# A change to a kernel

A Trainium2 kernel in raw Bass. Each change is traced through the code before it is run; then its result is given, and at the end why.

## The inputs

From the reference program:

~~~python
D_MODEL = 1024
BATCH = 1
SEQ = 256
DEPTH = 2
PLE_DIM = 256
D_FF = 2816
POOL_WINDOWS = (2, 4, 8, 16)
POOL_GROUP = D_MODEL // 8
POOL_WIDTH = len(POOL_WINDOWS) * POOL_GROUP
SGU_HEADS = 4
SGU_HEAD_DIM = D_MODEL // 8
SGU_WIDTH = SGU_HEADS * SGU_HEAD_DIM
CHUNK = 128
CONV_WIDTH = D_MODEL // 2
CONV_KERNEL = 31
N_BRANCH = 3
OFF_POOL = 0
OFF_U = OFF_POOL + POOL_WIDTH
OFF_V = OFF_U + SGU_WIDTH
OFF_GLU_A = OFF_V + SGU_WIDTH
OFF_GLU_B = OFF_GLU_A + CONV_WIDTH
OFF_GATES = OFF_GLU_B + CONV_WIDTH
IN_COLS = OFF_GATES + N_BRANCH * D_MODEL
EPS = 1e-6
kernel_name = "hybrid_pool_sgu_conformer_gated_trunk"
_drawn_inputs = setup_inputs
def setup_inputs(seed: int = 0) -> dict:
    key = jax.random.key(seed)
    ks = iter(jax.random.split(key, 40))
    L = DEPTH
    def w(shape, fan_in):
        return jax.random.normal(next(ks), shape, jnp.float32) * (fan_in ** -0.5)
    def gain(shape):
        return 1.0 + 0.05 * jax.random.normal(next(ks), shape, jnp.float32)
    def bias(shape):
        return 0.02 * jax.random.normal(next(ks), shape, jnp.float32)
    return {
        "x": jax.random.normal(next(ks), (BATCH, SEQ, D_MODEL), jnp.float32),
        "p": jax.random.normal(next(ks), (DEPTH, BATCH, SEQ, PLE_DIM), jnp.float32),
        "ffn1_pre_g": gain((L, D_MODEL)),
        "ffn1_w_gate": w((L, D_MODEL, D_FF), D_MODEL),
        "ffn1_w_up": w((L, D_MODEL, D_FF), D_MODEL),
        "ffn1_w_down": w((L, D_FF, D_MODEL), D_FF),
        "ffn1_post_g": gain((L, D_MODEL)),
        "mix_pre_g": gain((L, D_MODEL)),
        "w_in": w((L, D_MODEL, IN_COLS), D_MODEL),
        "pool_w": w((L, len(POOL_WINDOWS), POOL_GROUP, POOL_GROUP), POOL_GROUP),
        "pool_scale": gain((L, POOL_WIDTH)),
        "w_pool_out": w((L, POOL_WIDTH, D_MODEL), POOL_WIDTH),
        "sgu_ln_g": gain((L, SGU_WIDTH)),
        "sgu_ln_b": bias((L, SGU_WIDTH)),
        "sgu_w_s": w((L, SGU_HEADS, CHUNK, CHUNK), CHUNK),
        "sgu_b_s": 1.0 + 0.1 * jax.random.normal(next(ks), (L, SGU_HEADS, CHUNK), jnp.float32),
        "w_sgu_out": w((L, SGU_WIDTH, D_MODEL), SGU_WIDTH),
        "conv_dw_k": w((L, CONV_KERNEL, 1, CONV_WIDTH), CONV_KERNEL),
        "conv_dw_b": bias((L, CONV_WIDTH)),
        "conv_ln_g": gain((L, CONV_WIDTH)),
        "conv_ln_b": bias((L, CONV_WIDTH)),
        "w_conv_out": w((L, CONV_WIDTH, D_MODEL), CONV_WIDTH),
        "w_out": w((L, D_MODEL, D_MODEL), D_MODEL),
        "mix_post_g": gain((L, D_MODEL)),
        "ffn2_pre_g": gain((L, D_MODEL)),
        "ffn2_w_gate": w((L, D_MODEL, D_FF), D_MODEL),
        "ffn2_w_up": w((L, D_MODEL, D_FF), D_MODEL),
        "ffn2_w_down": w((L, D_FF, D_MODEL), D_FF),
        "ffn2_post_g": gain((L, D_MODEL)),
        "ple_w_proj": w((L, PLE_DIM, D_MODEL), PLE_DIM),
        "ple_pre_g": gain((L, D_MODEL)),
        "ple_w_gate": w((L, D_MODEL, D_MODEL), D_MODEL),
        "ple_post_g": gain((L, D_MODEL)),
    }
def setup_inputs(seed=0):
    import zlib
    import numpy as np
    out = dict(_drawn_inputs(seed))
    spreads = {}
    factors = {'sgu_ln_g': 4.472,
     'sgu_ln_b': 8.0,
     'conv_dw_b': 3.565,
     'conv_ln_g': 2.745,
     'conv_ln_b': 8.0,
     'ffn2_post_g': 3.133,
     'ple_pre_g': 4.16}
    for name, (base, spread) in spreads.items():
        noise = np.random.default_rng([zlib.crc32(name.encode()), seed]).standard_normal(out[name].shape)
        drawn = base * np.exp(spread * noise) if base else spread * noise
        out[name] = __import__('jax').numpy.asarray(drawn.astype(out[name].dtype))
    for name, factor in factors.items():
        out[name] = (out[name] * factor).astype(out[name].dtype)
    return out
~~~

## The kernel

This version passes the check below. Parts that the changes do not touch are left out, as marked.

~~~python
from contextlib import ExitStack
import concourse.bass as bass
from concourse import mybir
ALU = mybir.AluOpType
ACT = mybir.ActivationFunctionType
F32 = mybir.dt.float32
F32R = mybir.dt.float32r
P = 128
EPS = 1e-6
RING = 3
UNIT = 2048
BANK = 512
POOL_WINDOWS = (2, 4, 8, 16)
def hybrid_trunk(nc, A, out):
    DEPTH, D, F = A["ffn1_w_gate"].shape
    SEQ = A["x"].shape[1]
    TT = SEQ // P
    KD = D // P
    FC = 2 * P
    NCH = F // FC
    GR = len(POOL_WINDOWS)
    WB = A["w_pool_out"].shape[1]
    CB = WB // P
# ... lines 24 to 36 left out
    U_OUT = [[n + 5, n + 6], [n + 15, n + 16], [n + 17, n + 18]]
    U_WOUT = n + 19
    U_FFN2 = U_WOUT + 4
    U_EMB = U_FFN2 + FFN_UNITS
    U_PLEG = U_EMB + 1
    UNITS = U_PLEG + 5
# ... lines 43 to 46 left out
    with ExitStack() as ctx:
        def sb(name, shape, dt=F32):
            return ctx.enter_context(nc.sbuf_tensor(name, [P] + shape, dt))
# ... lines 50 to 56 left out
        def at(name, l, k, by=1):
            return l * (per_layer[name] * by) + k * by
        raw = sb("raw", [RING, UNIT])
        w_hi = sb("w_hi", [RING, UNIT], F32R)
        w_lo = sb("w_lo", [RING, UNIT], F32R)
        h = sb("h", [TT, D])
        xs = sb("xs", [TT, D])
        nt_hi = sb("nt_hi", [KD, SEQ], F32R)
        nt_lo = sb("nt_lo", [KD, SEQ], F32R)
# ... lines 66 to 72 left out
        acc = sb("acc", [CB, SEQ])
        gates = sb("gates", [KD, SEQ])
        merged = sb("merged", [KD, SEQ])
        y_hi = sb("y_hi", [3, CB, SEQ], F32R)
        y_lo = sb("y_lo", [3, CB, SEQ], F32R)
        u = sb("u", [CB, SEQ])
        ctmp = sb("ctmp", [CB, SEQ])
# ... lines 80 to 84 left out
        pt_hi = sb("pt_hi", [2, SEQ], F32R)
        pt_lo = sb("pt_lo", [2, SEQ], F32R)
# ... lines 87 to 102 left out
        NV = len(VECS)
        vec4 = sb("vec4", [NV, CB])
        tap = sb("tap", [TAPS, CB])
        vec_rows = u[:, 0, 0:P]
        tap_rows = u[:, 1, 0:P]
        ws = ctmp[:, 0:2, :].rearrange("p c (h s) -> p (c h) s", h=2)
        p_in = ctmp[:, 2:4, :]
        pooled = merged[:, 0:CB, :]
# ... lines 111 to 114 left out
        def gate_of(b, k):
            if b == 0:
                return gates[:, 4 * k:4 * k + 4, :]
            return (sum_a, sum_b)[k] if b == 1 else xs[:, k, :].rearrange("p (c n) -> p c n", c=CB)
        vf = xs[:, 0, :].rearrange("p (t n) -> p t n", t=TT)
        junk = gates[:, :, :].rearrange("p k n -> p (k n)").rearrange("p (t n) -> p t n", t=TT)
        us = xs[:, 0, :].rearrange("p (c n) -> p c n", c=CB)
        s1 = xs[:, 1, :].rearrange("p (c n) -> p c n", c=CB)
        half_sum = [ctmp[:, 0, :], ctmp[:, 1, :]]
        v_hi = y_hi[:, 2, :, :].rearrange("p c n -> p (c n)").rearrange("p (t n) -> p t n", t=TT)
        v_lo = y_lo[:, 2, :, :].rearrange("p c n -> p (c n)").rearrange("p (t n) -> p t n", t=TT)
        ge = merged[:, :, :].rearrange("p k n -> p (k n)").rearrange("p (t n) -> p t n", t=TT)
        ps = ctx.enter_context(nc.psum_tensor("ps", [P, 8, BANK], F32))
        def pair(b):
            return ps[:, b, :].rearrange("p (c n) -> p c n", c=2)
# ... lines 130 to 133 left out
        def quads(s, t, b):
            bank = 2 + b if t == 1 else b if s == 3 else 4 + b
            return ps[:, bank, :].rearrange("p (k n) -> p k n", k=4)
        def half(b):
# ... lines 138 to 143 stand in the diff
            if c == NCH - 1:
                return y_hi[:, 0, 0:2, :], y_lo[:, 0, 0:2, :]
            return act_hi[:, c % 2, :, :], act_lo[:, c % 2, :, :]
        landed = [sem(f"landed{s}", UNITS // RING) for s in range(RING)]
        for name, per in {
            "w_hi_ready": UNITS, "w_lo_ready": UNITS, "unit_done": UNITS,
            "h_ready": 16, "ssq_ready": 32, "ms_ready": 16, "rstd_ready": 16, "xn_ready": 16,
            "xt_done": 16, "nt_hi_ready": 16, "nt_lo_ready": 16, "pre_gain_landed": 4, "row_gained": 16, "tile0_done": 4,
# ... lines 152 to 157 left out
            "pooled_hi": 1, "pooled_lo": 1, "v_gelu": 2, "v_stats": 2, "v_ready": 1,
            "v_ms": 2, "v_rstd": 2, "v_hi_ready": 1, "v_lo_ready": 1,
            "u_gelu": 2, "yp_hi": 4, "yp_lo": 4, "act_turned": 4, "half_lo_ready": 3,
# ... lines 161 to 168 stand in the diff
            "sp_waited": 0, "pool_waited": 0, "dve_waited": 0, "pe_waited": 0,
        }.items():
            sem(name, per)
        S = sems
# ... lines 173 to 180 left out
        def landing(n):
            return n % RING, n // RING + 1
# ... lines 183 to 186 left out
        def _(sp):
            def load(src, l, n, first=False, wait=None):
                s = n % RING
                if not first:
                    sp.wait_ge(S["w_lo_ready"], at("w_lo_ready", l, n - 2) if wait is None else wait)
                    after(sp, "sp_waited")
                k = src.shape[1]
                dst = raw[:, s, 0:k * src.shape[2]].rearrange("p (k n) -> p k n", k=k)
# ... lines 195 to 201 left out
            def ffn(l, f, base):
# ... lines 203 to 209 left out
                with sp.Fori(0, (NCH - 5) // 2) as i:
                    for k in range(2):
                        n = base + 5 + 3 * k
                        lo = at("w_lo_ready", l, n - 2) + i * 6
# ... lines 214 to 271 left out
        def _(pool):
# ... lines 273 to 280 left out
            for j in range(16):
                last = g.memset(inv[:, GR - 1, j:j + 1], 1.0 / (j + 1))
            last.then_inc(S["inv_ready"], 1)
# ... lines 284 to 332 left out
            with pool.Fori(0, DEPTH) as l:
# ... lines 334 to 345 left out
                g.tensor_tensor(crs[:, :], cvar[:, :], minus_half[:, :].broadcast_to([P, TT]), ALU.pow
                                ).then_inc(S["crstd_ready"], 1)
# ... lines 348 to 365 left out
        def _(act):
            sc = nc.scalar
            def split(l, n, ud=None, ld=None):
                s, k = landing(n)
                act.wait_ge(S[landed[s]], at(landed[s], l, k, 16) if ld is None else ld)
                if ud is not False:
                    act.wait_ge(S["unit_done"], at("unit_done", l, n - 2) if ud is None else ud)
                w = width(n)
                sc.activation(w_hi[:, s, 0:w], raw[:, s, 0:w], ACT.Copy).then_inc(S["w_hi_ready"], 1)
# ... lines 375 to 385 left out
            def rows_hi(l, s, t):
                for b in range(2):
                    act.wait_ge(S["xt_done"], at("xt_done", l, 4 * s + 2 * t + b + 1))
                    sc.activation(nt_hi[:, 4 * b:4 * b + 4, t * P:(t + 1) * P], quads(s, t, b), ACT.Copy
                                  ).then_inc(S["nt_hi_ready"], 1)
            def boundary(l, q, a):
# ... lines 392 to 394 left out
                rows_hi(l, q + 1, 0)
# ... lines 396 to 400 left out
                rows_hi(l, q + 1, 1)
                if q == 0:
                    split(l, a + 5)
            def sigmoid_gate(l, c, par, n_done):
                act.wait_ge(S["unit_done"], n_done)
                sc.activation(sg[:, par, :, :], pair(gate_bank(par)), ACT.Sigmoid).then_inc(S["sg_ready"], 1)
            def chunk_hi(c, prod_val, free_val):
# ... lines 408 to 410 left out
                sc.activation(chunk_parts(c)[0], prod[:, c % 2, :, :], ACT.Copy).then_inc(S["act_hi_ready"], 1)
            def ffn(l, f, base):
# ... lines 413 to 424 left out
                for c in range(2):
# ... lines 426 to 428 left out
                    if f == 0 and c == 0:
                        for k, (dst, b) in enumerate(((wst_hi[:, :, :], 1), (pt_hi[:, :, :], 2))):
                            act.wait_ge(S["prep_done"], at("prep_done", l, k + 1))
                            src = ps[:, b, :].rearrange("p (c n) -> p c n", c=dst.shape[1])
                            sc.activation(dst, src, ACT.Copy).then_inc(S["prep_hi"], 1)
                    split(l, n + 4)
                    act.wait_ge(S["act_turned"], at("act_turned", l, 2 * f + c + 1))
                    sc.activation(act_hi[:, c, :, :], pair(gate_bank(c)), ACT.Copy).then_inc(S["act_hi_ready"], 1)
# ... lines 437 to 443 left out
                n = base + 3 * NCH - 10
                chunk(NCH - 3, n, freed=at("unit_done", l, n))
                down(n + 2)
# ... lines 447 to 458 stand in the diff
            with act.Fori(0, DEPTH) as l:
                ffn(l, 0, U_FFN1)
                split(l, U_V + 3)
                act.wait_ge(S["unit_done"], at("unit_done", l, U_V + 2))
                for t in range(TT):
                    sc.activation(vf[:, t, :], ps[:, 4 + t, :], ACT.Gelu).then_inc(S["v_gelu"], 1)
                split(l, U_V + 4)
                for i in range(2):
                    split(l, U_GLU + 2 * i + 3)
                    act.wait_ge(S["unit_done"], at("unit_done", l, U_GLU + 2 * i + 2))
                    sc.activation(ctmp[:, 2 * i:2 * i + 2, :], pair(2 * i + 1), ACT.Sigmoid
# ... lines 470 to 472 left out
                    for c in range(2 * i, 2 * i + 2):
                        sc.activation(acc[:, c, :], xg[:, c, 0:SEQ], ACT.Identity, bias=vec4[:, 1, c:c + 1],
                                      scale=tap[:, 0, c:c + 1]).then_inc(S["conv_begun"], 1)
                for i in range(2):
                    act.wait_ge(S["unit_done"], at("unit_done", l, U_POOL + i + 1))
                    sc.activation(pooled[:, 2 * i:2 * i + 2, :], pair(6 + i), ACT.Copy).then_inc(S["px_ready"], 1)
                    split(l, U_POOL + i + 3)
                for i in range(2):
                    act.wait_ge(S["unit_done"], at("unit_done", l, U_U + i + 1))
                    sc.activation(u[:, 2 * i:2 * i + 2, :], pair(i), ACT.Gelu).then_inc(S["u_gelu"], 1)
                    split(l, U_U + i + 3)
                    if i == 0:
                        act.wait_ge(S["pooled_ready"], at("pooled_ready", l, 1))
                        sc.activation(pl_hi, pooled, ACT.Copy).then_inc(S["pooled_hi"], 1)
                    else:
                        act.wait_ge(S["v_ready"], at("v_ready", l, 1))
                        sc.activation(v_hi, vf, ACT.Copy).then_inc(S["v_hi_ready"], 1)
                for b in range(3):
                    for k, n in enumerate(U_GATE[b]):
# ... lines 492 to 496 left out
                        if b == 2 and k == 3:
                            act.wait_ge(S["centred"], at("centred", l, 1))
                            sc.activation(ctmp[:, :, :], acc[:, :, :], ACT.Square).then_inc(S["csq_ready"], 1)
                        sc.activation(gate_of(b, k // 2)[:, 2 * (k % 2):2 * (k % 2) + 2, :],
                                      pair(6 + k % 2), ACT.Sigmoid).then_inc(S["gate_sig"], 1)
                        split(l, n + 3)
                        if n == U_PW - 1:
                            act.wait_ge(S["unit_done"], at("unit_done", l, U_PW + 1))
                            for i in range(GR):
                                sc.activation(y_hi[:, 0, i, :], pair(2 + i // 2)[:, i % 2, :], ACT.Copy,
                                              scale=vec4[:, 0, i:i + 1]).then_inc(S["yp_hi"], 1)
                            split(l, U_PW + 3)
                        if b == 1 and k == 1:
                            act.wait_ge(S["us_ready"], at("us_ready", l, 1))
                            sc.activation(y_hi[:, 1, :, :], us, ACT.Copy).then_inc(S["us_hi"], 1)
# ... lines 512 to 530 stand in the diff
                    split(l, n + 3)
                boundary(l, 1, U_WOUT + 1)
                ffn(l, 1, U_FFN2)
                split(l, U_EMB + 3)
                for k in range(2):
                    split(l, U_PLEG + k + 3)
                def gate_sigmoid(t):
                    if t == 0:
                        act.wait_ge(S["tile0_done"], at("tile0_done", l, 4))
                    else:
                        act.wait_ge(S["unit_done"], at("unit_done", l, UNITS))
                    for b in range(2):
                        sc.activation(ge[:, t, half(b)], ps[:, 2 * t + b, :], ACT.Sigmoid).then_inc(S["ple_sig"], 1)
# ... lines 544 to 546 left out
                        square(NORM_OUT[3], t, b, ge[:, t, half(b)])
                gate_sigmoid(0)
                with act.If(DEPTH - 1 - l):
                    square_ge(0)
# ... lines 551 to 558 stand in the diff
                    rows_hi(l + 1, 0, 1)
                with act.Else():
                    square_ge(0)
                    gate_sigmoid(1)
                    square_ge(1)
        @block.vector
        def _(dve):
            v = nc.vector
            def split(l, n, hi=None):
                s, w = n % RING, width(n)
                dve.wait_ge(S["w_hi_ready"], at("w_hi_ready", l, n + 1) if hi is None else hi)
                v.tensor_tensor(w_lo[:, s, 0:w], raw[:, s, 0:w], w_hi[:, s, 0:w].bitcast(F32), ALU.subtract
                                ).then_inc(S["w_lo_ready"], 1)
            def scale_rows(l, s, t, val, gain_landed=True):
                e = NORM_IN[s]
                dve.wait_ge(S["rstd_ready"], val)
                if t == 0 and gain_landed:
                    dve.wait_ge(S["pre_gain_landed"], at("pre_gain_landed", l, s, 16))
                for b in range(2):
                    v.scalar_tensor_tensor(xs[:, t, half(b)], h[:, t, half(b)], rs[:, e, t:t + 1],
                                           pre_gain[:, half(b)], ALU.mult, ALU.mult).then_inc(S["xn_ready"], 1)
            def rows_lo(l, s, t, halves=(0, 1)):
                for b in halves:
                    dve.wait_ge(S["nt_hi_ready"], at("nt_hi_ready", l, 4 * s + 2 * t + b + 1))
# ... lines 583 to 594 stand in the diff
                if t == 0:
                    dve.wait_ge(S[f"gain_landed{slot}"], at(f"gain_landed{slot}", l, count, 16))
                for b in range(2):
                    dve.wait_ge(S["ssq_ready"], half_sums(l, q, k, b))
                    v.scalar_tensor_tensor(xs[:, t, half(b)], source[:, half(b)], weight, gain[:, slot, half(b)],
                                           ALU.mult, ALU.mult).then_inc(S["row_gained"], 1)
            def add_rows(l, q, t, val):
# ... lines 602 to 604 left out
                for b in range(2):
                    v.scalar_tensor_tensor(h[:, t, half(b)], xs[:, t, half(b)], rs[:, e, t:t + 1],
                                           h[:, t, half(b)], ALU.mult, ALU.add).then_inc(S["h_ready"], 1)
            def boundary(l, q, a, weight):
                gain_rows(l, q, 0, 1, weight, rows(0))
                add_rows(l, q, 0, sums("rstd_ready", l, q, 1))
                scale_rows(l, q + 1, 0, sums("rstd_ready", l, q, 2))
                if q < 2:
                    first_lo(l, q + 1, a + 3)
                else:
                    split(l, a + 3)
                    rows_lo(l, 3, 0)
# ... lines 617 to 621 left out
                scale_rows(l, q + 1, 1, sums("rstd_ready", l, q, 4))
                rows_lo(l, q + 1, 1)
                if q == 0:
                    split(l, a + 5)
            def ffn(l, f, base):
                c0 = NCH * f
                def prepare():
                    dve.wait_ge(S["vecs_turned"], at("vecs_turned", l, 1))
                    v.tensor_copy(vec4[:, :, :], ps[:, 0, 0:NV * CB].rearrange("p (a c) -> p a c", a=NV)
                                  ).then_inc(S["vecs_ready"], 1)
                    v.tensor_copy(tap[:, :, :], ps[:, 0, P:P + TAPS * CB].rearrange("p (a c) -> p a c", c=CB)
                                  ).then_inc(S["vecs_ready"], 1)
                    for k, (hi, lo, b) in enumerate(((wst_hi, wst_lo, 1), (pt_hi, pt_lo, 2))):
                        dve.wait_ge(S["prep_hi"], at("prep_hi", l, k + 1))
                        src = ps[:, b, :].rearrange("p (c n) -> p c n", c=hi.shape[1])
                        v.tensor_tensor(lo[:, :, :], src, hi[:, :, :].bitcast(F32), ALU.subtract
                                        ).then_inc(S["prep_lo"], 1)
                def chunk(c, n, off=0, coff=0):
                    par = c % 2
                    dve.wait_ge(S["sg_ready"], at("sg_ready", l, c0 + c + 1) + coff)
                    v.tensor_tensor(sg[:, par, :, :], sg[:, par, :, :], pair(gate_bank(par)), ALU.mult
                                    ).then_inc(S["gate_read"], 1)
                    split(l, n + 3, hi=at("w_hi_ready", l, n + 4) + off)
                    dve.wait_ge(S["unit_done"], at("unit_done", l, n + 2) + off)
                    dve.wait_ge(S["gate_read"], at("gate_read", l, c0 + c + 1) + coff)
                    v.tensor_tensor(prod[:, par, :, :], sg[:, par, :, :], pair(up_bank(par)), ALU.mult
# ... lines 648 to 650 left out
                    split(l, n + 4, hi=at("w_hi_ready", l, n + 5) + off)
# ... lines 652 to 654 left out
                    v.tensor_tensor(lo, whole, hi.bitcast(F32), ALU.subtract).then_inc(S["act_lo_ready"], 1)
# ... lines 656 to 658 left out
                with dve.Fori(0, (NCH - 5) // 2) as i:
                    for k in range(2):
                        n = base + 5 + 3 * k
                        chunk(2 + k, n, off=i * 6, coff=i * 2)
                        split(l, n + 5, hi=at("w_hi_ready", l, n + 6) + i * 6)
# ... lines 664 to 669 left out
            v.memset(xg[:, :, 0:PAD], 0.0)
            dve.wait_ge(S["inv_ready"], 1)
            for gi in range(GR - 1):
# ... lines 673 to 681 stand in the diff
            with dve.Fori(0, DEPTH) as l:
                ffn(l, 0, U_FFN1)
                jobs = [(j, c + i) for c in range(0, CB, 2) for j in range(1, TAPS) for i in range(2)]
                total = len(jobs)
                def convolve(count):
                    if not jobs:
                        return
                    for _ in range(min(count, len(jobs))):
                        j, c = jobs.pop(0)
                        src = xg[:, c, j:j + SEQ]
# ... lines 692 to 695 left out
                        ins = v.scalar_tensor_tensor(acc[:, c, :], src, tap[:, j, c:c + 1], acc[:, c, :],
                                                     ALU.mult, ALU.add)
# ... lines 698 to 702 left out
                def steps_done():
                    dve.wait_ge(S["dve_step"], at("dve_step", l, steps[0]))
# ... lines 705 to 708 left out
                steps_done()
# ... lines 710 to 715 left out
                for t in range(TT):
                    step(v.scalar_tensor_tensor(vf[:, t, :], vf[:, t, :], vmv[:, t, 0:1], vln_g[:, :],
                                                ALU.subtract, ALU.mult))
                split(l, U_GLU + 3)
                steps_done()
                dve.wait_ge(S["v_rstd"], at("v_rstd", l, 2))
                for t in range(TT):
                    last = v.scalar_tensor_tensor(vf[:, t, :], vf[:, t, :], vrs[:, t:t + 1], vln_b[:, :],
                                                  ALU.mult, ALU.add)
                last.then_inc(S["v_ready"], 1)
                dve.wait_ge(S["vecs_ready"], at("vecs_ready", l, 2))
                for i in range(2):
                    dve.wait_ge(S["glu_sig"], at("glu_sig", l, i + 1))
                    v.tensor_tensor(xg[:, 2 * i:2 * i + 2, PAD:], ctmp[:, 2 * i:2 * i + 2, :], pair(2 * i), ALU.mult
# ... lines 730 to 741 left out
                for gi, w in enumerate(POOL_WINDOWS):
# ... lines 743 to 745 left out
                    step(v.tensor_tensor(target[:, gi:, d:], source[:, gi:, d:], source[:, gi:, 0:SEQ - d], ALU.add))
                    steps_done()
                    source = target
                W0 = POOL_WINDOWS[-1]
                for k, part_sums in enumerate((sum_a, sum_b)):
                    ins = v.tensor_tensor(part_sums[:, k::2, 0:W0], part_sums[:, k::2, 0:W0], inv[:, k::2, :], ALU.mult)
                step(ins)
                for gi, w in enumerate(POOL_WINDOWS):
                    part_sums = (sum_a, sum_b)[gi % 2]
                    v.scalar_tensor_tensor(pooled[:, gi, W0:], part_sums[:, gi, W0:], 1.0 / w, pooled[:, gi, W0:],
                                           ALU.mult, ALU.subtract)
                steps_done()
                for k, part_sums in enumerate((sum_a, sum_b)):
                    ins = v.tensor_tensor(pooled[:, k::2, 0:W0], part_sums[:, k::2, 0:W0], pooled[:, k::2, 0:W0],
                                          ALU.subtract)
# ... lines 761 to 765 left out
                v.tensor_tensor(pl_lo, pooled, pl_hi.bitcast(F32), ALU.subtract).then_inc(S["pooled_lo"], 1)
# ... lines 767 to 770 left out
                v.tensor_tensor(v_lo, vf, v_hi.bitcast(F32), ALU.subtract).then_inc(S["v_lo_ready"], 1)
                xa = u[:, :, :]
                def weigh(b, k):
                    bank = out_bank(b, k)
                    made = ps[:, bank:bank + 2, :].rearrange("p b (c n) -> p (b c) n", c=2)
                    dve.wait_ge(S["unit_done"], at("unit_done", l, U_OUT[b][k] + 1))
                    dve.wait_ge(S["gate_sig"], at("gate_sig", l, 4 * b + 2 * k + 2))
                    v.tensor_tensor(merged[:, 4 * k:4 * k + 4, :] if b == 0 else gate_of(b, k), gate_of(b, k), made,
# ... lines 779 to 785 stand in the diff
                    split(l, n + 3)
                    convolve((4, 4, 0, 8)[k])
                    if n == U_PW - 1:
                        for i in range(GR):
                            if i % 2 == 0:
                                dve.wait_ge(S["yp_hi"], at("yp_hi", l, i + 2))
                            v.scalar_tensor_tensor(y_lo[:, 0, i, :], pair(2 + i // 2)[:, i % 2, :],
                                                   vec4[:, 0, i:i + 1], y_hi[:, 0, i, :].bitcast(F32),
                                                   ALU.mult, ALU.subtract).then_inc(S["yp_lo"], 1)
                        split(l, U_PW + 3)
                        convolve(5)
                for n in U_OUT[0]:
                    split(l, n + 3)
                    convolve(8)
                def sum_tiles(i):
                    dve.wait_ge(S["tap_added"], at("tap_added", l, (i + 1) * total // 2))
                    v.tensor_tensor(half_sum[i], acc[:, 2 * i, :], acc[:, 2 * i + 1, :], ALU.add
# ... lines 803 to 805 left out
                for k, n in enumerate(U_GATE[1] + U_GATE[2]):
                    if k == 6:
                        dve.wait_ge(S["stat_done"], at("stat_done", l, 1))
                        mean = ps[:, 4, 0:SEQ].unsqueeze(1).broadcast_to([P, CB, SEQ])
                        v.tensor_tensor(acc[:, :, :], acc[:, :, :], mean, ALU.subtract
                                        ).then_inc(S["centred"], 1)
                        weigh(0, 0)
                    if k == 7:
                        weigh(0, 1)
                        break
                    split(l, n + 3)
                    if k == 1:
                        dve.wait_ge(S["s_done"], at("s_done", l, 1))
                        for c in range(TT):
                            part = (slice(None), slice(None), slice(c * P, (c + 1) * P))
                            gated = ps[:, 4:6, :].rearrange("p b (c n) -> p (b c) n", c=2)
                            step(v.tensor_tensor(s1[part], gated[part], bs[:, :, :], ALU.add))
                        steps_done()
                        dve.wait_ge(S["u_gelu"], at("u_gelu", l, 2))
                        v.tensor_tensor(us, s1, u[:, :, :], ALU.mult).then_inc(S["us_ready"], 1)
                        convolve(4)
                        dve.wait_ge(S["us_hi"], at("us_hi", l, 1))
                        v.tensor_tensor(y_lo[:, 1, :, :], us, y_hi[:, 1, :, :].bitcast(F32), ALU.subtract
# ... lines 829 to 835 left out
                v.tensor_scalar(cvar[:, :], ps[:, 5, 0:TT], EPS, None, ALU.add).then_inc(S["cvar_ready"], 1)
                dve.wait_ge(S["crstd_ready"], at("crstd_ready", l, 1))
                for t in range(TT):
                    ins = v.tensor_scalar(diag[:, t, :], ident[:, :], crs[:, t:t + 1], None, ALU.mult)
# ... lines 840 to 871 stand in the diff
                boundary(l, 1, U_WOUT + 1, 1.0)
                ffn(l, 1, U_FFN2)
                split(l, U_EMB + 3)
                for k in range(2):
                    split(l, U_PLEG + k + 3)
                def gate_rows(t):
                    for b in range(2):
                        dve.wait_ge(S["ple_sig"], at("ple_sig", l, 2 * t + b + 1))
                        v.tensor_tensor(ge[:, t, half(b)], ge[:, t, half(b)], ps[:, 4 + 2 * t + b, :], ALU.mult
                                        ).then_inc(S["ge_ready"], 1)
                gate_rows(0)
# ... lines 883 to 892 stand in the diff
                    split(l, UNITS + 2)
                    rows_lo(l + 1, 0, 1)
                with dve.Else():
# ... lines 896 to 901 left out
        def _(pe):
# ... lines 903 to 907 left out
            def loaded(l, n, off=0):
                pe.wait_ge(S["w_lo_ready"], at("w_lo_ready", l, n + 1) + off)
            def turn(l, s, t):
                for k in range(KD):
                    if k % 4 == 0:
                        pe.wait_ge(S["xn_ready"], at("xn_ready", l, 4 * s + 2 * t + k // 4 + 1))
# ... lines 914 to 921 stand in the diff
                tok = slice(0, SEQ)
                for c in range(tiles):
                    if c == tiles // 2 and between is not None:
                        between()
                    for k in range(kt):
                        at_ = slice(k * w + c * P, k * w + (c + 1) * P)
                        ins = product(pair(bank + c // 2)[:, c % 2, tok], w_hi[:, s, at_], w_lo[:, s, at_],
                                      x_hi[:, k, tok], x_lo[:, k, tok], k == 0, k == kt - 1)
                return ins
            def across(n, bank, col, t, first=None, second=None):
                x_at = slice(t * P, (t + 1) * P)
                for k in range(KD):
# ... lines 934 to 937 left out
                    at_ = slice(k * FC, (k + 1) * FC)
                    ins = product(ps[:, bank, col:col + FC], nt_hi[:, k, x_at], nt_lo[:, k, x_at],
                                  w_hi[:, n % RING, at_], w_lo[:, n % RING, at_], k == 0, k == KD - 1)
                return ins
            def first_units(l, s, n, count, place):
                def halves(t, b):
                    if t == 0 and b == 0:
# ... lines 945 to 951 stand in the diff
                    across(n + i, *place(i, 0), 0, None, (lambda: turn(l, s, 1)) if i == 2 else None)
                if count == 2:
                    turn(l, s, 1)
# ... lines 955 to 957 left out
            def by_token(t, n, base, x_hi, x_lo, k0, kt, start, stop, between=None):
                s = n % RING
                x_at = slice(t * P, (t + 1) * P)
                for k in range(kt):
                    if k == kt - 1 and between is not None:
                        between()
                    for b in range(2):
                        at_ = slice(k * D + b * BANK, k * D + (b + 1) * BANK)
                        ins = product(ps[:, base + 2 * t + b, :], x_hi[:, k0 + k, x_at], x_lo[:, k0 + k, x_at],
                                      w_hi[:, s, at_], w_lo[:, s, at_], start and k == 0, stop and k == kt - 1)
                return ins
            def done(ins):
                ins.then_inc(S["unit_done"], 1)
            def last_three(l, n, part, following=None):
                for t in range(TT):
                    for k in range(3):
                        if t == 0:
                            loaded(l, n + k)
                        last = t == 1 and k == 2 and following is not None
                        ins = part(k, t, (lambda: turn(l, following, 0)) if last else None)
                        if t == 1:
                            done(ins)
                    if t == 0:
                        ins.then_inc(S["tile0_done"], 1)
            def ffn(l, f, base):
                c0 = NCH * f
                def gate(c, n, off=0, coff=0):
                    loaded(l, n, off)
                    pe.wait_ge(S["gate_read"], at("gate_read", l, c0 + c - 1) + coff)
                    done(by_channel(n, gate_bank(c), nt_hi, nt_lo, KD, 2))
                def up(c, n, off=0, coff=0):
                    loaded(l, n, off)
                    pe.wait_ge(S["prod_ready"], at("prod_ready", l, c0 + c - 1) + coff)
                    done(by_channel(n, up_bank(c), nt_hi, nt_lo, KD, 2))
                def down(c, n, off=0, coff=0, start=False):
                    loaded(l, n, off)
                    pe.wait_ge(S["act_lo_ready"], at("act_lo_ready", l, c0 + c + 1) + coff)
                    for t in range(TT):
                        ins = by_token(t, n, 0, *chunk_parts(c), 0, 2, start, False)
                    done(ins)
                def last_down(k, t, between):
                    c = NCH - 3 + k
                    pe.wait_ge(S["act_lo_ready"], at("act_lo_ready", l, c0 + c + 1))
                    return by_token(t, base + 3 * NCH - 3 + k, 0, *chunk_parts(c), 0, 2, False, k == 2, between)
                if f == 0:
                    turn(l, 0, 0)
# ... lines 1004 to 1050 left out
                last_three(l, n, last_down, 2 * f + 1)
            pe.wait_ge(S["ident_ready"], 1)
            with pe.Fori(0, DEPTH) as l:
                ffn(l, 0, U_FFN1)
                first_units(l, 1, U_V, 2, lambda i, t: (4 + t, i * FC))
                for k in range(4):
                    n = U_GLU + k
                    loaded(l, n)
                    done(by_channel(n, k, nt_hi, nt_lo, KD, 2))
                for k in range(2):
                    n = U_POOL + k
                    loaded(l, n)
                    done(by_channel(n, 6 + k, nt_hi, nt_lo, KD, 2))
                for i in range(2):
# ... lines 1065 to 1067 left out
                    done(by_channel(n, i, nt_hi, nt_lo, KD, 2))
                def gates_unit(b, k):
# ... lines 1070 to 1073 left out
                    else:
                        pe.wait_ge(S["px_ready"], at("px_ready", l, j + 1))
                    done(by_channel(n, 6 + k % 2, nt_hi, nt_lo, KD, 2))
                def out_unit(b, k, between=None):
# ... lines 1078 to 1084 stand in the diff
                    gates_unit(0, k)
                loaded(l, U_PW)
                pe.wait_ge(S["xg_ready"], at("xg_ready", l, 2))
                pe.wait_ge(S["pooled_lo"], at("pooled_lo", l, 1))
                s = U_PW % RING
                for i in range(GR):
                    ins = product(pair(2 + i // 2)[:, i % 2, :], w_hi[:, s, i * P:(i + 1) * P],
                                  w_lo[:, s, i * P:(i + 1) * P], pl_hi[:, i, :], pl_lo[:, i, :], True, True)
# ... lines 1093 to 1107 left out
                def means():
                    for i in range(2):
                        pe.wait_ge(S["acc_summed"], at("acc_summed", l, i + 1))
                        ins = te.matmul(ps[:, 4, 0:SEQ], mean_w[:, :], half_sum[i], start=i == 0, stop=i == 1)
# ... lines 1112 to 1115 left out
                def variances():
                    pe.wait_ge(S["gate_sig"], at("gate_sig", l, 12))
                    pe.wait_ge(S["csq_ready"], at("csq_ready", l, 1))
                    for t in range(TT):
                        for c in range(CB):
                            ins = te.matmul(ps[:, 5, t:t + 1], ctmp[:, c, t * P:(t + 1) * P], mean_w[:, 0:1],
                                            start=c == 0, stop=c == CB - 1)
                    ins.then_inc(S["stat_done"], 1)
                def roots():
                    pe.wait_ge(S["diag_ready"], at("diag_ready", l, 1))
                    for t in range(TT):
                        ins = te.matmul(ps[:, 4, SEQ + t * P:SEQ + (t + 1) * P], ones[:, :], diag[:, t, :],
                                        start=True, stop=True)
                    ins.then_inc(S["stat_done"], 1)
                pe.wait_ge(S["gate_sig"], at("gate_sig", l, 11))
                pe.wait_ge(S["us_lo"], at("us_lo", l, 1))
# ... lines 1132 to 1141 stand in the diff
                    ins = by_token(t, U_WOUT, 0, nt_hi, nt_lo, 0, 2, True, False)
                done(ins)
                def last_out(k, t, between):
                    if k == 1:
                        pe.wait_ge(S["mg_lo"], at("mg_lo", l, 2))
                    return by_token(t, U_WOUT + 1 + k, 0, nt_hi, nt_lo, 2 + 2 * k, 2, False, k == 2,
                                    between)
                last_three(l, U_WOUT + 1, last_out, 2)
                ffn(l, 1, U_FFN2)
                loaded(l, U_EMB)
                pe.wait_ge(S["prod_ready"], at("prod_ready", l, 2 * NCH))
# ... lines 1153 to 1168 stand in the diff
    "conv_dw_k", "conv_dw_b", "conv_ln_g", "conv_ln_b", "w_conv_out", "w_out", "mix_post_g", "ffn2_pre_g",
    "ffn2_w_gate", "ffn2_w_up", "ffn2_w_down", "ffn2_post_g", "ple_w_proj", "ple_pre_g", "ple_w_gate",
    "ple_post_g",
# ... lines 1172 to 1186 left out
~~~

## The check

Each version is built for the chip and then run in the instruction-level simulator with its race detector on. The run must end, and the outputs must be finite and agree with the reference within bounds. A version can fail by a data race, a semaphore race, a deadlock, NaN or inf, wrong values, a read of memory that it has not written, or a refusal by the build. The simulator fills memory that was never written with NaN and refuses most reads of bytes that still belong to an earlier tile. The race detector takes semaphore waits and drains, with what follows from them, as order. Queue order serves between TensorE's matmuls and transposes, except in the row-tile case below; on another engine it does not order a compute instruction's write after an earlier compute instruction's read, whatever the distance. It also counts as data races, when nothing orders them, two engines on one PSUM bank and 32-partition quadrant, reads included; two matmuls from different row tiles of one tiling mode into one bank and quadrant; and two Pool instructions in which different Q7 cores both read or both write the same 16 partitions, the cores being counted from each operand's start partition. A wait on an engine's compute instruction covers its earlier compute instructions. Most reads of SBUF or PSUM bytes last written under another tensor's name are refused, padding included.

## Change 1, to the kernel above

~~~diff
--- before.py
+++ after.py
@@ -138,6 +138,8 @@
             return slice(b * BANK, (b + 1) * BANK)
         def rows(t, base=0):
             return ps[:, base + 2 * t:base + 2 * t + 2, :].rearrange("p b n -> p (b n)")
+        OUT_READ = ((1, 2), (3, 5), (4, 6))
+        MERGED = ((0, 0), (1, 3), (2, 4))
         def out_bank(b, k):
             return ((0, 2), (6, 0), (2, 4))[b][k]
         def chunk_parts(c):
@@ -161,8 +163,8 @@
             "s_done": 1, "us_ready": 1, "us_hi": 1, "us_lo": 1,
             "gate_sig": 12, "out_read": 6, "merged_ready": 4, "mg_hi": 2, "mg_lo": 2,
             "tap_added": PAD * CB, "stat_done": 3, "centred": 1, "csq_ready": 1, "cvar_ready": 1,
-            "crstd_ready": 1, "diag_ready": 1, "z_ready": 1, "zsig_ready": 1,
-            "conv_y": 1, "cy_hi": 1, "cy_lo": 1,
+            "crstd_ready": 1, "diag_ready": 1, "z_ready": 2, "zsig_ready": 2,
+            "conv_y": 2, "cy_hi": 2, "cy_lo": 2,
             "ple_sig": 4, "ge_ready": 4, "acc_summed": 2, "conv_begun": 4,
             "first_gain_landed": 0, "x_landed0": 0, "x_landed1": 0, "zero_ready": 0, "ident_ready": 0, "const_ready": 0,
             "inv_ready": 0, "stored": 0,
@@ -447,12 +449,14 @@
                 chunk(NCH - 2, n + 3, freed=at("unit_done", l, n + 3))
                 chunk(NCH - 1, n + 5)
                 boundary(l, 2 * f, n + 7)
-            for t in range(TT):
+            def square_x(t):
                 act.wait_ge(S[f"x_landed{t}"], 16)
                 for b in range(2):
                     square(NORM_IN[0], t, b, h[:, t, half(b)])
+            square_x(0)
+            rows_hi(0, 0, 0)
             split(0, 0, ud=False)
-            rows_hi(0, 0, 0)
+            square_x(1)
             for n in (1, 2):
                 split(0, n, ud=False)
             rows_hi(0, 0, 1)
@@ -512,19 +516,22 @@
                     if b == 0:
                         for n in U_OUT[0]:
                             split(l, n + 3)
-                act.wait_ge(S["z_ready"], at("z_ready", l, 1))
-                for c in range(CB):
-                    last = sc.activation(ctmp[:, c, :], acc[:, c, :], ACT.Sigmoid,
-                                         bias=vec4[:, 3, c:c + 1], scale=vec4[:, 2, c:c + 1])
-                last.then_inc(S["zsig_ready"], 1)
-                act.wait_ge(S["conv_y"], at("conv_y", l, 1))
-                sc.activation(y_hi[:, 2, :, :], u[:, :, :], ACT.Copy).then_inc(S["cy_hi"], 1)
+                for i in range(2):
+                    act.wait_ge(S["z_ready"], at("z_ready", l, i + 1))
+                    for c in range(2 * i, 2 * i + 2):
+                        last = sc.activation(ctmp[:, c, :], acc[:, c, :], ACT.Sigmoid,
+                                             bias=vec4[:, 3, c:c + 1], scale=vec4[:, 2, c:c + 1])
+                    last.then_inc(S["zsig_ready"], 1)
+                for i in range(2):
+                    act.wait_ge(S["conv_y"], at("conv_y", l, i + 1))
+                    m = slice(2 * i, 2 * i + 2)
+                    sc.activation(y_hi[:, 2, m, :], u[:, m, :], ACT.Copy).then_inc(S["cy_hi"], 1)
                 for n in U_OUT[1]:
                     split(l, n + 3)
                 for k, n in enumerate(U_OUT[2]):
                     if k == 0:
                         split(l, n + 3)
-                    act.wait_ge(S["merged_ready"], at("merged_ready", l, 2 + k + 1))
+                    act.wait_ge(S["merged_ready"], at("merged_ready", l, MERGED[2][k]))
                     sc.activation(nt_hi[:, 4 * k:4 * k + 4, :], merged[:, 4 * k:4 * k + 4, :], ACT.Copy
                                   ).then_inc(S["mg_hi"], 1)
                 for n in (U_OUT[2][1], U_WOUT):
@@ -551,8 +558,8 @@
                     split(l, UNITS)
                     square_in(l + 1, 0, 0)
                     gate_sigmoid(1)
+                    rows_hi(l + 1, 0, 0)
                     square_ge(1)
-                    rows_hi(l + 1, 0, 0)
                     split(l, UNITS + 1)
                     square_in(l + 1, 0, 1)
                     split(l, UNITS + 2)
@@ -583,12 +590,15 @@
                     part = (slice(None), slice(4 * b, 4 * b + 4), slice(t * P, (t + 1) * P))
                     v.tensor_tensor(nt_lo[part], quads(s, t, b), nt_hi[part].bitcast(F32), ALU.subtract
                                     ).then_inc(S["nt_lo_ready"], 1)
+            def half_unit_lo(l, n, b):
+                if b == 0:
+                    dve.wait_ge(S["w_hi_ready"], at("w_hi_ready", l, n + 1))
+                part = (slice(None), n % RING, slice(b * UNIT // 2, (b + 1) * UNIT // 2))
+                v.tensor_tensor(w_lo[part], raw[part], w_hi[part].bitcast(F32), ALU.subtract
+                                ).then_inc(S[("half_lo_ready", "w_lo_ready")[b]], 1)
             def first_lo(l, s, n):
-                dve.wait_ge(S["w_hi_ready"], at("w_hi_ready", l, n + 1))
-                for b, name in enumerate(("half_lo_ready", "w_lo_ready")):
-                    part = (slice(None), n % RING, slice(b * UNIT // 2, (b + 1) * UNIT // 2))
-                    v.tensor_tensor(w_lo[part], raw[part], w_hi[part].bitcast(F32), ALU.subtract
-                                    ).then_inc(S[name], 1)
+                for b in range(2):
+                    half_unit_lo(l, n, b)
                     rows_lo(l, s, 0, (b,))
             def gain_rows(l, q, t, k, weight, source):
                 slot, count = q % 2, q // 2 + 1
@@ -673,9 +683,9 @@
                 last = v.tensor_scalar(inv[:, gi, :], inv[:, GR - 1, :], 1.0 / POOL_WINDOWS[gi], None, ALU.max)
             last.then_inc(S["const_ready"], 1)
             dve.wait_ge(S["first_gain_landed"], 16)
-            for t in range(TT):
-                scale_rows(0, 0, t, t + 1, gain_landed=False)
+            scale_rows(0, 0, 0, 1, gain_landed=False)
             first_lo(0, 0, 0)
+            scale_rows(0, 0, 1, 2, gain_landed=False)
             for n in (1, 2):
                 split(0, n)
             rows_lo(0, 0, 1)
@@ -779,7 +789,7 @@
                                     ALU.mult).then_inc(S["out_read"], 1)
                 def add_branch(b, k):
                     m = slice(4 * k, 4 * k + 4)
-                    dve.wait_ge(S["out_read"], at("out_read", l, 2 * b + k + 1))
+                    dve.wait_ge(S["out_read"], at("out_read", l, OUT_READ[b][k]))
                     v.tensor_tensor(merged[:, m, :], merged[:, m, :], gate_of(b, k), ALU.add
                                     ).then_inc(S["merged_ready"], 1)
                 for k, n in enumerate(U_GATE[0]):
@@ -840,32 +850,41 @@
                 ins.then_inc(S["diag_ready"], 1)
                 split(l, U_GATE[2][3] + 3)
                 dve.wait_ge(S["stat_done"], at("stat_done", l, 3))
-                root = ps[:, 4, SEQ:2 * SEQ].unsqueeze(1).broadcast_to([P, CB, SEQ])
-                v.tensor_tensor(acc[:, :, :], acc[:, :, :], root, ALU.mult).then_inc(S["z_ready"], 1)
-                dve.wait_ge(S["z_ready"], at("z_ready", l, 1))
+                pairs = [slice(0, 2), slice(2, 4)]
+                root = ps[:, 4, SEQ:2 * SEQ].unsqueeze(1).broadcast_to([P, 2, SEQ])
+                for m in pairs:
+                    v.tensor_tensor(acc[:, m, :], acc[:, m, :], root, ALU.mult).then_inc(S["z_ready"], 1)
+                dve.wait_ge(S["z_ready"], at("z_ready", l, 2))
                 for c in range(CB):
                     ins = v.tensor_scalar(xa[:, c, :], acc[:, c, :], vec4[:, 2, c:c + 1], vec4[:, 3, c:c + 1],
                                           ALU.mult, ALU.add)
                 step(ins)
+                steps_done()
+                for i, m in enumerate(pairs):
+                    dve.wait_ge(S["zsig_ready"], at("zsig_ready", l, i + 1))
+                    v.tensor_tensor(xa[:, m, :], xa[:, m, :], ctmp[:, m, :], ALU.mult).then_inc(S["conv_y"], 1)
+                for i, m in enumerate(pairs):
+                    dve.wait_ge(S["cy_hi"], at("cy_hi", l, i + 1))
+                    v.tensor_tensor(y_lo[:, 2, m, :], xa[:, m, :], y_hi[:, 2, m, :].bitcast(F32), ALU.subtract
+                                    ).then_inc(S["cy_lo"], 1)
                 weigh(1, 0)
-                steps_done()
-                dve.wait_ge(S["zsig_ready"], at("zsig_ready", l, 1))
-                v.tensor_tensor(xa, xa, ctmp[:, :, :], ALU.mult).then_inc(S["conv_y"], 1)
+                split(l, U_OUT[1][0] + 3)
                 add_branch(1, 0)
-                dve.wait_ge(S["cy_hi"], at("cy_hi", l, 1))
-                v.tensor_tensor(y_lo[:, 2, :, :], xa, y_hi[:, 2, :, :].bitcast(F32), ALU.subtract
-                                ).then_inc(S["cy_lo"], 1)
-                split(l, U_OUT[1][0] + 3)
-                weigh(1, 1)
-                add_branch(1, 1)
-                for k in range(2):
-                    weigh(2, k)
-                    add_branch(2, k)
-                    split(l, (U_OUT[1][1], U_OUT[2][0])[k] + 3)
+                split(l, U_OUT[1][1] + 3)
+                def merged_lo(k):
                     dve.wait_ge(S["mg_hi"], at("mg_hi", l, k + 1))
                     m = slice(4 * k, 4 * k + 4)
                     v.tensor_tensor(nt_lo[:, m, :], merged[:, m, :], nt_hi[:, m, :].bitcast(F32), ALU.subtract
                                     ).then_inc(S["mg_lo"], 1)
+                weigh(2, 0)
+                add_branch(2, 0)
+                weigh(1, 1)
+                merged_lo(0)
+                add_branch(1, 1)
+                split(l, U_OUT[2][0] + 3)
+                weigh(2, 1)
+                add_branch(2, 1)
+                merged_lo(1)
                 split(l, U_OUT[2][1] + 3)
                 assert steps[0] == DVE_STEPS, steps
                 split(l, U_WOUT + 3)
@@ -883,10 +902,12 @@
                 with dve.If(DEPTH - 1 - l):
                     gain_rows(l, 3, 0, 1, 1.0, ge[:, 0, :])
                     add_rows(l, 3, 0, sums("rstd_ready", l, 3, 1))
+                    for b in range(2):
+                        half_unit_lo(l, UNITS, b)
                     scale_rows(l + 1, 0, 0, sums("rstd_ready", l, 3, 2))
                     gate_rows(1)
+                    rows_lo(l + 1, 0, 0)
                     gain_rows(l, 3, 1, 3, 1.0, ge[:, 1, :])
-                    first_lo(l + 1, 0, 0)
                     add_rows(l, 3, 1, sums("rstd_ready", l, 3, 3))
                     split(l, UNITS + 1)
                     scale_rows(l + 1, 0, 1, sums("rstd_ready", l, 3, 4))
@@ -914,8 +935,8 @@
                     ins = te.transpose(quads(s, t, k // 4)[:, k % 4, :], xs[:, t, k * P:(k + 1) * P], ident[:, :])
                     if k % 4 == 3:
                         ins.then_inc(S["xt_done"], 1)
-            def rows_split(l, s, t):
-                pe.wait_ge(S["nt_lo_ready"], at("nt_lo_ready", l, 4 * s + 2 * t + 2))
+            def rows_split(l, s, t, b):
+                pe.wait_ge(S["nt_lo_ready"], at("nt_lo_ready", l, 4 * s + 2 * t + b + 1))
             def by_channel(n, bank, x_hi, x_lo, kt, tiles, between=None):
                 s = n % RING
                 w = width(n) // kt
@@ -945,7 +966,7 @@
                         pe.wait_ge(S["half_lo_ready"], at("half_lo_ready", l, s + 1))
                     elif t == 0:
                         loaded(l, n)
-                    pe.wait_ge(S["nt_lo_ready"], at("nt_lo_ready", l, 4 * s + 2 * t + b + 1))
+                    rows_split(l, s, t, b)
                 across(n, *place(0, 0), 0, lambda: halves(0, 0), lambda: halves(0, 1))
                 for i in range(1, count):
                     loaded(l, n + i)
@@ -1078,7 +1099,7 @@
                     n = U_OUT[b][k]
                     loaded(l, n)
                     if (b, k) in ((1, 1), (2, 0)):
-                        pe.wait_ge(S["out_read"], at("out_read", l, 2 - k))
+                        pe.wait_ge(S["out_read"], at("out_read", l, OUT_READ[0][1 - k]))
                     done(by_channel(n, out_bank(b, k), y_hi[:, b, :, :], y_lo[:, b, :, :], CB, 4,
                                     between=between))
                 for k in range(3):
@@ -1132,10 +1153,10 @@
                 out_unit(1, 0, variances)
                 roots()
                 out_unit(1, 1)
-                pe.wait_ge(S["cy_lo"], at("cy_lo", l, 1))
+                pe.wait_ge(S["cy_lo"], at("cy_lo", l, 2))
                 for k in range(2):
                     out_unit(2, k)
-                pe.wait_ge(S["out_read"], at("out_read", l, 4))
+                pe.wait_ge(S["out_read"], at("out_read", l, OUT_READ[1][1]))
                 loaded(l, U_WOUT)
                 pe.wait_ge(S["mg_lo"], at("mg_lo", l, 1))
                 for t in range(TT):
@@ -1153,16 +1174,20 @@
                 for t in range(TT):
                     ins = by_token(t, U_EMB, 4, pt_hi, pt_lo, 0, 2, True, True)
                 done(ins)
-                rows_split(l, 3, 0)
+                rows_split(l, 3, 0, 0)
                 for k in range(2):
                     loaded(l, U_PLEG + k)
                     by_token(0, U_PLEG + k, 0, nt_hi, nt_lo, k, 1, k == 0, False)
-                turn(l, 3, 1)
-                rows_split(l, 3, 1)
+                    if k == 0:
+                        turn(l, 3, 1)
+                rows_split(l, 3, 1, 0)
                 for k in range(2):
                     done(by_token(1, U_PLEG + k, 0, nt_hi, nt_lo, k, 1, k == 0, False))
-                last_three(l, U_PLEG + 2, lambda k, t, between: by_token(
-                    t, U_PLEG + 2 + k, 0, nt_hi, nt_lo, 2 + 2 * k, 2, False, k == 2))
+                def last_gate(k, t, between):
+                    if k == 1:
+                        rows_split(l, 3, t, 1)
+                    return by_token(t, U_PLEG + 2 + k, 0, nt_hi, nt_lo, 2 + 2 * k, 2, False, k == 2)
+                last_three(l, U_PLEG + 2, last_gate)
 _INS = [
     "x", "p", "ffn1_pre_g", "ffn1_w_gate", "ffn1_w_up", "ffn1_w_down", "ffn1_post_g", "mix_pre_g", "w_in",
     "pool_w", "pool_scale", "w_pool_out", "sgu_ln_g", "sgu_ln_b", "sgu_w_s", "sgu_b_s", "w_sgu_out",
~~~

### Trace

1. Hunks in diff order.
 - `OUT_READ`, `MERGED`: count tables for `out_read` and `merged_ready`.
 - Semaphores `z_ready`, `zsig_ready`, `conv_y`, `cy_hi`, `cy_lo`: 1 to 2 per layer.
 - ACT prologue: `square_x(0)`, `rows_hi(0,0,0)`, `split(0,0)`, `square_x(1)`.
 - ACT conv tail in pairs of channel tiles: `ctmp`, `acc`, `u`, `y_hi[:,2]`; merged wait through `MERGED`.
 - ACT layer end: `rows_hi(l+1,0,0)` before `square_ge(1)`.
 - DVE `half_unit_lo` factored out of `first_lo`; prologue `scale_rows` for tile 1 after `first_lo`.
 - DVE `add_branch` waits through `OUT_READ`; conv tail in pairs; weigh/add/merged_lo reordered.
 - DVE layer end: half units early, `rows_lo(l+1,0,0)` before `gain_rows` of tile 1.
 - PE: `rows_split` gains `b`; `out_unit` waits through `OUT_READ`; `cy_lo` and W_OUT waits renumbered; the gate projection at the layer end waits per half (banks 0-3, `nt_lo_ready`).

2. Count tables. DVE issues `weigh` as (0,0), (0,1), (1,0), (2,0), (1,1), (2,1), so `out_read` reaches 1..6 in that order. `OUT_READ = ((1, 2), (3, 5), (4, 6))` agrees. `add_branch` runs (1,0), (2,0), (1,1), (2,1), giving `merged_ready` 1..4. ACT waits `MERGED[2]` = 2 and 4: half 0 is complete at 2, half 1 at 4. Each `add_branch` waits on a later `weigh` than the add that wrote the same half, so its read of `merged` is covered. The tables close.

3. Can the new DVE order cycle with PE and ACT? Take n = 0: units 15, 16 are branch 1; 17, 18 branch 2; 19 W_OUT.
 - DVE `split` 18 needs ACT's `split` 18, which needs unit 15 done. DVE `split` 19 needs unit 16, whose `out_read` wait is 1. Neither needs `cy_lo`.
 - PE unit 17 waits `cy_lo` 2, which DVE issues before `weigh(1, 0)`.
 - ACT `split` 20 needs unit 17; then `merged_ready` 2 releases `mg_hi` 1 for `merged_lo(0)`. DVE `split` 20 follows.
 - Unit 18 writes banks 4-5, last read before `z_ready`; PE has waited `cy_lo` 2, which follows.
 - W_OUT writes banks 0-3 after `out_read` 5, which covers `weigh(2,0)` (banks 2-3) and `weigh(1,1)` (banks 0-1).
 No cycle and no early overwrite.

4. Conv pairs. ACT reads `acc[:, 0:2]` after `z_ready` 1 while DVE writes `acc[:, 2:4]`: disjoint. DVE waits `z_ready` 2, then `steps_done()` before multiplying `xa`. `zsig_ready` i+1 guards `ctmp` pair i, `conv_y` i+1 guards `u` pair i, and `cy_hi` i+1 guards `y_hi` pair i. `root` is one PSUM operand shaped [P, 2, SEQ], matching the pair. The semaphores' per-layer counts of 2 match two increments. Closed.

5. Prologue. ACT now waits `xt_done` 1 and 2 before `square_x(1)`. PE's first turn needs `xn_ready` 1 and 2, from `scale_rows(0, 0, 0, 1, ...)`, which needs `rstd_ready` 1. Whether Pool makes that count from tile 0 alone lies in left-out lines; the separate counts 1 and 2 fit it, but this point stays open. The rest flows: ACT `split(0,0)` frees `half_unit_lo(0,0,0)`, then `square_x(1)` frees `scale_rows` of tile 1.

6. Layer end on ACT and DVE. `half_unit_lo(l, UNITS, b)` needs ACT `split(l, UNITS)`, issued before `square_in(l + 1, 0, 0)`; it needs unit UNITS-3, which PE finishes without later DVE work. `rows_hi(l+1,0,0)` waits for PE's next-layer turn into banks 4-5 (`quads` with s=0, t=0), which needs `xn_ready` from a `scale_rows` already issued. `rows_lo(l+1,0,0)` still stands after `gate_rows(1)`, so the next layer's `nt_lo_ready` wait still covers the reads of banks 6-7. `gain_rows` of tile 1 then waits on `square_ge(1)`. No cycle.

7. PE layer end, tile 0. `quads(3, 0, b)` is bank `b`: 0 and 1. `by_token(0, U_PLEG + k, 0, ...)` writes `base + 2 * t + b`: also banks 0 and 1. The new `rows_split(l, 3, 0, 0)` waits `nt_lo_ready` 13 of 16 in the layer, proving only the reads of bank 0. Is bank 1 overwritten while DVE's b=1 subtraction still reads it?
 `loaded(l, U_PLEG)` also stands in front. In ACT, `a = base + 3 * NCH - 3`, so with three units per chunk `a + 3` is `U_EMB`; DVE's boundary for q=2 does `split(l, a + 3)` and directly `rows_lo(l, 3, 0)`. The split of `U_PLEG` is the next unit and so comes after both halves; its increment covers them. Tile 0 closes by that line.

8. PE layer end, tile 1. `quads(3, 1, b)` has `bank = 2 + b if t == 1`: banks 2 and 3. `by_token(1, U_PLEG + k, 0, ..., k, 1, ...)` runs `for b in range(2)` into banks 2 and then 3. Before it stands only `rows_split(l, 3, 1, 0)`: `nt_lo_ready` at 4*3 + 2*1 + 0 + 1 = 15. That is the increment of `rows_lo(l, 3, 1)` with b=0, reading bank 2. The old wait was 16.
 The b=1 work on bank 3: ACT `rows_hi(l, 3, 1)` copies `quads(3, 1, 1)` to `nt_hi[:, 4:8, ...]`; DVE waits `nt_hi_ready` 16 and subtracts from the same bank, incrementing to 16.
 Does another wait cover it, as in step 7? No `loaded` stands between `turn(l, 3, 1)` and these matmuls. `loaded` of `U_PLEG` and `U_PLEG + 1` stands in the first loop. `U_PLEG + 1` is a+5; the boundary's printed a+5 split is for q == 0 only, and the next printed split is `U_EMB + 3` = a+6, so a+5's is in the left-out lines before `scale_rows(l, q + 1, 1, ...)`. The old PE code confirms it: both units were loaded before `turn(l, 3, 1)`, without which no tile-1 `rows_lo` can read. So those increments precede the bank 3 read and do not cover it.

9. Timing of step 8. After count 15, PE runs the bank-2 product of unit `U_PLEG`, then starts on bank 3 with its start flag. DVE's b=1 subtraction is only being issued at that time. The Trainium skill's PSUM page says engines must be kept apart per bank and quadrant, by semaphore; nothing here does so. PE's queue order covers its own transposes, not the reads by ACT and DVE. `rows_split(l, 3, t, 1)` in `last_gate` comes only at k=1 of the last three units, after bank 3 has been written. This is an unordered write against reads in layer 0.

10. Remaining place. The operand need itself is satisfied: `U_PLEG + 0/1` use k = 0, 1 and `last_gate` k=0 uses 2, 3, all in half 0; k=1 uses 4, 5 after the second wait. Only the PSUM reuse was lost with the full wait.

11. Forecast: the reordered branches and conv pairs hold, and the Pool point in the prologue stays unproved but plausible. The fault is the tile-1 gate projection writing PSUM bank 3 after `nt_lo_ready` 15, while ACT's and DVE's reads of `quads(3, 1, 1)` have no order against it. A data race is expected on every schedule.

Verdict before the run: it fails with a data race (chance of passing: 5 in 100).

### Result

The version failed with a data race.

~~~text
PsumBankConflict: PSUM bank conflict (core 0): PE WRITE(ps) and the earlier Activation READ(ps) both use PSUM bank 3, partitions 0-31, and nothing orders them: the earlier instruction is Activation instruction #232 and engine PE is only synchronized with Activation instructions through #231.
Prior Instruction I-1825 : ACT Activation wait:S[xt_done]>=R[Activation_tmp_1822] out=[dt.float32r@nt_hi_set+1152:[[2048, 128], [256, 4], [1, 128]]] in=[dt.float32@ps_set+1536:[[4096, 128], [1, 512]], 0, 1, 0] func=ActivationFunctionType.Copy  update:S[nt_hi_ready]++1
Current Instruction I-7259 :  PE Matmult out=[dt.float32@ps_set+1536:[[4096, 128], [1, 512]]] in=[dt.float32r@w_hi_set+2560:[[6144, 128], [1, 512]], dt.float32r@nt_hi_set+128:[[2048, 128], [1, 128]]] start_tensor_calc=True stop_tensor_calc=False tile_size=(128, 128) tile_position=(0, 0) 
~~~

## Trying a fix

Steps 8 and 9 found this fault. Bank 3 in the message is `quads(3, 1, 1)`: Activation #232 (I-1825) is its `rows_hi` copy, while `nt_lo_ready` 15 orders PE only through #231. I-7259 is the `b` = 1 start product. The wait must count 16, before both banks are written.

~~~diff
--- before.py
+++ after.py
@@ -1181,5 +1181,5 @@
                     if k == 0:
                         turn(l, 3, 1)
-                rows_split(l, 3, 1, 0)
+                rows_split(l, 3, 1, 1)
                 for k in range(2):
                     done(by_token(1, U_PLEG + k, 0, nt_hi, nt_lo, k, 1, k == 0, False))
~~~

Count 16 follows DVE's subtraction from bank 3, which itself waited for ACT's copy, so both reads precede the first tile-1 product. Neither read depends on that product, so the wait adds no cycle. Tile 0 keeps its split wait, and the later wait at `k == 1` is merely satisfied already. The remaining risk is the reordered layer end, which the first failure may have hidden; its printed counts and banks close. Chance of passing: 90 in 100.

The patched version passed the check.

The pass confirms that waiting for `nt_lo_ready` 16 removes the conflict and that nothing it hid fails; the patched version was not run on a chip. The patch cures the fault. "The wait must count 16, before both banks are written" is too strong: only bank 3 needs 16. It gives up tile 1's half wait, so the bank 2 product can no longer overlap the bank 3 reads, and `last_gate`'s second wait is idle for tile 1.

## Why change 1 failed

The rule is in the check and in the Trainium skill's PSUM page: two engines on one bank and quadrant need a semaphore between them. Before the change, the full-tile wait for 16 supplied it. The chip does not arbitrate; an overlap raises an error and gives wrong data, and an early write would spoil what DVE reads. So a chip is exposed to harm; no chip was run.

The trace in hindsight. Step 8 decided it, and step 9 named ACT's read beside DVE's. The message names the ACT read; the DVE read of bank 3 is equally unordered by the code, but no report of it was printed.

One sentence of step 8 is false: "No `loaded` stands between `turn(l, 3, 1)` and these matmuls." The change moves that turn behind unit `U_PLEG` inside the first loop, so `loaded(l, U_PLEG + 1)` does stand between. The conclusion holds all the same, because the old PE order puts DVE's split of `U_PLEG + 1` before its tile-1 `rows_lo`, so that increment does not cover the read of bank 3. That split's own line is left out; the reported conflict agrees with the placing.

Step 5 left Pool's `rstd_ready` open on left-out lines; the patched version keeps that prologue and passes, which settles it for the simulator. Step 7's tile-0 cover rests on a left-out line as well, the split of `U_PLEG`. The patched version still waits only for count 13 there, and its pass agrees with step 7.

To carry over. When a wait for a whole row tile is split into halves because the matmul's operands need only one half, also check which PSUM banks that matmul writes, and that this wait, or another before the write, covers every engine still reading the transposes in those banks.
